# A change to a kernel

A Trainium2 kernel in raw Bass. Each change is traced through the code before it is run; then its result is given, and at the end why.

## The inputs

From the reference program:

~~~python
D_MODEL = 1024
BATCH = 1
SEQ = 4096
DEPTH = 1
CHUNK = 64
D_MIX = D_MODEL
ML_WIDTH = D_MIX // 2
ML_HEADS = 4
ML_HEAD_DIM = ML_WIDTH // ML_HEADS
SB_WIDTH = D_MIX - ML_WIDTH
SB_HEADS = 8
SB_HEAD_DIM = SB_WIDTH // SB_HEADS
CONV_K = 4
Q_BLOCK = 128
EPS = 1e-6
IN_SIZES = [2 * ML_WIDTH,
            ML_WIDTH,
            ML_WIDTH,
            ML_WIDTH,
            2 * ML_HEADS,
            SB_WIDTH,
            SB_WIDTH,
            SB_WIDTH,
            SB_WIDTH]
N_IN = sum(IN_SIZES)
IN_SPLITS = [int(s) for s in np.cumsum(IN_SIZES)[:-1]]
kernel_name = "hymba_mlstm_stickbreaking_layer"
_drawn_inputs = setup_inputs
def setup_inputs(seed: int = 0) -> dict:
    key = jax.random.key(seed)
    ks = jax.random.split(key, 14)
    f32 = jnp.float32
    x = jax.random.normal(ks[0], (BATCH, SEQ, D_MODEL), f32)
    c = jax.random.normal(ks[1], (BATCH, D_MODEL), f32)
    w_ada = jax.random.normal(ks[2], (D_MODEL, 3 * D_MODEL), f32) * (0.5 * D_MODEL ** -0.5)
    b_ada = 0.02 * jax.random.normal(ks[3], (3 * D_MODEL,), f32)
    g_pre = 1.0 + 0.02 * jax.random.normal(ks[4], (D_MODEL,), f32)
    w_in = jax.random.normal(ks[5], (D_MODEL, N_IN), f32) * (D_MODEL ** -0.5)
    b_igate = 0.1 * jax.random.normal(ks[6], (ML_HEADS,), f32)
    b_fgate = jnp.linspace(3.0, 6.0, ML_HEADS, dtype=f32) + 0.02 * jax.random.normal(ks[7], (ML_HEADS,), f32)
    conv_w = jax.random.normal(ks[8], (CONV_K, 2 * ML_WIDTH), f32) * (CONV_K ** -0.5)
    conv_b = 0.02 * jax.random.normal(ks[9], (2 * ML_WIDTH,), f32)
    g_ml_head = 1.0 + 0.02 * jax.random.normal(ks[10], (ML_HEADS, ML_HEAD_DIM), f32)
    w_out = jax.random.normal(ks[11], (D_MIX, D_MODEL), f32) * (D_MIX ** -0.5)
    g_post = 1.0 + 0.02 * jax.random.normal(ks[12], (D_MODEL,), f32)
    return {"x": x, "c": c, "w_ada": w_ada, "b_ada": b_ada, "g_pre": g_pre,
            "w_in": w_in, "b_igate": b_igate, "b_fgate": b_fgate,
            "conv_w": conv_w, "conv_b": conv_b, "g_ml_head": g_ml_head,
            "w_out": w_out, "g_post": g_post}
def setup_inputs(seed=0):
    import zlib
    import numpy as np
    out = dict(_drawn_inputs(seed))
    spreads = {}
    factors = {'g_pre': 6.729, 'b_igate': 200.0, 'conv_b': 172.073, 'g_ml_head': 94.355, 'g_post': 77.918}
    for name, (base, spread) in spreads.items():
        noise = np.random.default_rng([zlib.crc32(name.encode()), seed]).standard_normal(out[name].shape)
        drawn = base * np.exp(spread * noise) if base else spread * noise
        out[name] = __import__('jax').numpy.asarray(drawn.astype(out[name].dtype))
    for name, factor in factors.items():
        out[name] = (out[name] * factor).astype(out[name].dtype)
    return out
~~~

## The kernel

This version passes the check below. Parts that the changes do not touch are left out, as marked.

~~~python
import concourse.bass as bass
from concourse import mybir
from contextlib import ExitStack
F32 = mybir.dt.float32
F32R = mybir.dt.float32r
BF16 = mybir.dt.bfloat16
ALU = mybir.AluOpType
ACT = mybir.ActivationFunctionType
P = 128
D = 1024
S = 4096
KT = D // P
CH = 512
NCH = S // CH
TPC = CH // P
NT = S // P
MH, MD = 4, 128
SH, SD = 8, 64
EPS = 1e-6
K_SCALE = float(MD) ** -0.5
Z_SCALE = float(SD) ** -0.5
BIG = 1.0e30
# ... lines 23 to 28 left out
        self.first, self.reg, self.per = self.now, reg, per
# ... lines 30 to 32 left out
    def value(self, more=0):
# ... lines 34 to 42 left out
    pool.affine_select(out=tile, in_=tile, compare_op=ALU.not_equal, fill=1.0, base=0,
                       pattern=[[-1, P]], channel_multiplier=1).then_inc(sem, 1)
def norm_tiles(nc, ctx):
    sb = lambda n, s: ctx.enter_context(nc.sbuf_tensor("n_" + n, s, F32, side="right"))
# ... lines 47 to 54 left out
        last = pe.matmul(row, csil[:, k:k + 1], w[:, k], start=(k == 0), stop=(k == KT - 1))
    return last
def stage_modulate(nc, x, c, w_ada, b_ada, g_pre, kept):
    NB = 2 * D // CH
    csil, acol, shcol, xt, x_in = (kept[k] for k in ("csil", "acol", "shcol", "xt", "x_in"))
    with ExitStack() as ctx:
        sb = lambda n, s, d=F32: ctx.enter_context(nc.sbuf_tensor("n_" + n, s, d))
        sem = lambda n: ctx.enter_context(nc.semaphore("n_" + n))
# ... lines 63 to 65 left out
        bank = [ctx.enter_context(nc.psum_tensor(f"n_row{k}", [P, CH], F32)) for k in range(NB + 1)]
        small_in, w_in = sem("small_in"), [sem(f"w_in{b}") for b in range(NB)]
        csig_ready, csil_ready = sem("csig_ready"), sem("csil_ready")
        row_done, mrow_ready, col_done, col_ready = sem("row_done"), sem("mrow_ready"), sem("col_done"), sem("col_ready")
# ... lines 70 to 111 left out
def stage_norm(nc, x, w_ada, b_ada, g_post, w_in, kept, weights, hT_d, gg_d):
    csil, acol, shcol, xt, x_in = (kept[k] for k in ("csil", "acol", "shcol", "xt", "x_in"))
    wraw, whi, wlo = weights
    W = whi.shape[2]
    with ExitStack() as ctx:
        sb = lambda n, s, d=F32: ctx.enter_context(nc.sbuf_tensor("n_" + n, s, d, side="right"))
        sem = lambda n: ctx.enter_context(nc.semaphore("n_" + n))
        wgate = sb("wgate", [P, KT, CH])
        grow, gprow = sb("grow", [1, D]), sb("gprow", [1, D])
        ident = sb("ident", [P, P])
# ... lines 122 to 124 left out
        var, rt, r0, r1, r2, rr = (sb(n, [P, TPC]) for n in ("var", "rt", "r0", "r1", "r2", "rr"))
        hout = sb("hout", [P, 2, KT, CH])
        bank = [ctx.enter_context(nc.psum_tensor(f"n_bank{k}", [P, CH], F32)) for k in range(8)]
        small_in, gate_in, gate_in2 = sem("gsmall_in"), sem("gate_in"), sem("gate_in2")
        id_ready, gate_row, gate_done = sem("id_ready"), sem("gate_row"), sem("gate_done")
# ... lines 130 to 270 left out
CONV, SPLIT, VO, ZV, GATED = range(5)
# ... lines 272 to 278 left out
def stage_project(nc, w_in, b_igate, b_fgate, conv_w, conv_b, g_ml, weights, hT_d, out):
    NG = len(GROUPS)
    W = 1024
    with ExitStack() as ctx:
        sb = lambda n, s, d=F32: ctx.enter_context(nc.sbuf_tensor("p_" + n, s, d))
        ps = lambda n, s, d=F32: ctx.enter_context(nc.psum_tensor("p_" + n, s, d))
        sem = lambda n: ctx.enter_context(nc.semaphore("p_" + n))
        wraw, whi, wlo = weights
# ... lines 287 to 290 left out
        tail = sb("tail", [P, 8, 3])
        cw, cb = sb("cw", [P, 4, 8]), sb("cb", [P, 8])
        gml = sb("gml", [P, CH])
        gbias = sb("gbias", [8, 1])
        bank = [ps(f"bank{k}", [P, CH]) for k in range(8)]
# ... lines 296 to 530 left out
        def _(dve):
# ... lines 532 to 541 left out
            for g, (kind, cols) in enumerate(GROUPS):
# ... lines 543 to 547 left out
                with dve.Fori(0, NCH // 2) as i:
# ... lines 549 to 556 left out
                    for p in range(2):
# ... lines 558 to 563 left out
                        for b in range(banks(kind)):
# ... lines 565 to 607 left out
                            else:
                                dve.wait_ge(st_a[s], 16 * slot[s].up())
                                dve.tensor_copy(oa[:, s], bank[b][:]).then_inc(free[b], 1)
                            if b == split_after(kind):
                                dve.wait_ge(h_hi, got.up())
                                dve.tensor_tensor(hlo[:, 1 - p], hraw[:], hhi[:, 1 - p].bitcast(F32), ALU.subtract).then_inc(h_lo, 1)
                        if kind == CONV:
# ... lines 615 to 820 stand in the diff
            act.wait_ge(g_act, 1)
# ... lines 822 to 869 stand in the diff
                                     op0=ALU.min, op1=ALU.subtract).then_inc(g_dve, 1)
# ... lines 871 to 881 stand in the diff
            for h in range(MH):
                dve.tensor_tensor_scan(mlast_row[:, h], b_before[:, h], tops[:, h], 0.0, ALU.add, ALU.max).then_inc(g_dve, 1)
# ... lines 884 to 895 stand in the diff
            dve.tensor_tensor(xs[:].rearrange("p c h -> p h c"), cols["mprev"][:], mlast[:], ALU.subtract).then_inc(g_dve, 1)
            dve.wait_ge(g_pe, 4)
# ... lines 898 to 937 stand in the diff
        sb = lambda n, s, dt=F32: ctx.enter_context(nc.sbuf_tensor("m_" + n, s, dt))
        ps = lambda n, s, dt=F32: ctx.enter_context(nc.psum_tensor("mp_" + n, s, dt))
        sem = lambda n: ctx.enter_context(nc.semaphore("m_" + n))
        ggb = sb("ggb", [P, D])
        ident, maskb = sb("ident", [P, P]), sb("maskb", [P, P])
# ... lines 943 to 949 stand in the diff
        state = sb("state", [P, MH, VW])
        dneg, den, rden = (sb(n, [P, MH]) for n in ("dneg", "den", "rden"))
        hp, hf = sb("hp", [P, MH, MD]), sb("hf", [P, MH, MD])
        sq, sqy = sb("sq", [P, MH, MD], BF16), sb("sqy", [P, 2, CH], BF16)
        yt = sb("yt", [P, 2, CH])
        ss, sv, sl, s0, s1, s2, s3 = (sb(n, [P, MH]) for n in ("ss", "sv", "sl", "s0", "s1", "s2", "s3"))
        ys, yv, yl, y0, y1, y2, y3 = (sb(n, [P, 2]) for n in ("ys", "yv", "yl", "y0", "y1", "y2", "y3"))
        shi, slo = sb("shi", [P, 2, MH, P], F32R), sb("slo", [P, 2, MH, P], F32R)
        mhi, mlo = sb("mhi", [P, MH, P], F32R), sb("mlo", [P, MH, P], F32R)
        t_ps, s_ps = ps("t", [P, MH, P]), ps("s", [P, MH, P])
        n_ps = [ps(f"n{k}", [P, 2, VW]) for k in range(2)]
        u_ps = [ps(f"u{k}", [P, 2, VW]) for k in range(2)]
# ... lines 962 to 968 stand in the diff
        def after(eng, semaphore, value):
            if not isinstance(value, int) or value > 0:
                eng.wait_ge(semaphore, value)
        def over_chunks(eng, body, ahead):
            body(0, 0, 0)
            body(1, 0, 1)
            pairs = (NT - 2 - ahead) // 2
            with eng.Fori(0, pairs) as i:
# ... lines 977 to 981 left out
        def _(sp):
            def load(c, p):
                dst = [(qT, d["mlq"][c]), (kT, d["mlk"][c])]
                for tile, src in dst:
                    sp.dma_start(tile[:, p], src).then_inc(ch_in[p], 16)
                rows = slice(c * P, (c + 1) * P) if isinstance(c, int) else bass.ds(c * P, P)
                sp.dma_start(v[:, p, :, 0:MD], d["v"][rows, :].rearrange("t (h e) -> t h e", h=MH)).then_inc(ch_in[p], 16)
                sp.dma_start(so[:, p], d["so"][rows, :].rearrange("t (h e) -> t h e", h=MH)).then_inc(ch_in[p], 16)
                sp.dma_start(szg[:, p], d["szg"][rows, :].rearrange("t (h e) -> t h e", h=MH)).then_inc(ch_in[p], 16)
                sp.dma_start(mb[:, p], d["m"][:, rows].unsqueeze(0).to_broadcast([P, MH, P])).then_inc(ch_in[p], 16)
                sp.dma_start(sbt[:, p], d["hsb"][c].rearrange("(k p) t -> p k t", p=P)).then_inc(ch_in[p], 16)
                sp.dma_start(gz[:, p], d["sbz"][:, rows].rearrange("(k p) t -> p k t", p=P)).then_inc(ch_in[p], 16)
# ... lines 994 to 1000 stand in the diff
            sp.dma_start(ggb[:], gg_d.to_broadcast([P, D])).then_inc(e["c_in"], 16)
            def store(c, p):
                after(sp, e["fin_done"], c + 1)
                rows = slice(c * P, (c + 1) * P) if isinstance(c, int) else bass.ds(c * P, P)
                sp.sem_inc(e["held"], 1)
                sp.dma_start(y[0, rows, :], ot[:, p]).then_inc(out_st[p], 16)
            def body(c, half, p):
                last = isinstance(c, int) and c == NT - 1
# ... lines 1009 to 1012 left out
                    sp.sem_inc(e["held"], 1)
# ... lines 1014 to 1023 left out
        def _(pool):
# ... lines 1025 to 1027 left out
            pool.affine_select(out=maskb[:], in_=maskb[:], compare_op=ALU.is_ge, fill=BIG, base=0,
                               pattern=[[1, P]], channel_multiplier=-1).then_inc(e["const"], 1)
# ... lines 1030 to 1040 left out
            def add_x(c, loads, p):
                pool.wait_ge(x_in[p], 16 * loads)
                pool.wait_ge(e["o_done"], 2 * c + 2)
                pool.tensor_tensor(ot[:, p], ot[:, p], xt[:, p], ALU.add).then_inc(e["fin_done"], 1)
            over_chunks(pool, body, 0)
            for c in (NT - 2, NT - 1):
                add_x(c, NT // 2, c % 2)
# ... lines 1048 to 1058 stand in the diff
                for h in range(MH):
                    last = pe.transpose(t_ps[:, h], kT[:, p, h], ident[:])
                last.then_inc(e["k_tr"], 1)
                after(pe, e["pm_done"], c)
                for h in range(MH):
                    last = pe.matmul(s_ps[:, h], kT[:, p, h], qT[:, p, h], start=True, stop=True)
                last.then_inc(e["s_done"], 1)
            def project(ks, parts, nb):
                for k in ks:
                    hi, lo = parts[0][:, k % MH], parts[1][:, k % MH]
                    cc = slice(nb * CH, (nb + 1) * CH)
                    for q, (a, b) in enumerate(((hi, whi), (hi, wlo), (lo, whi))):
                        last = pe.matmul(y_ps[nb][:], a, b[:, k, cc], start=(k == MH and q == 0), stop=(k == MH - 1 and q == 2))
# ... lines 1072 to 1077 left out
            def turn_h(c):
                after(pe, e["hf_done"], MH * (c + 1))
                after(pe, e["kn_done"], MH * (c + 2 if not (isinstance(c, int) and c == NT - 1) else c + 1))
                for h in range(MH):
                    last = pe.transpose(t_ps[:, h], hf[:, h], ident[:])
# ... lines 1083 to 1087 left out
            def recur(c, p):
# ... lines 1089 to 1092 left out
                for h in range(MH):
                    dst = n_ps[h // 2][:, h % 2]
                    pe.matmul(dst, pm[:, h], v[:, p, h], start=(h % 2 == 0), stop=False, skip_group_check=True)
                    last = pe.matmul(dst, qs[:, h], state[:, h], start=False, stop=(h % 2 == 1), skip_group_check=True)
                last.then_inc(e["n_done"], 1)
                after(pe, e["kn_done"], MH * (c + 1))
                for h in range(MH):
                    last = pe.matmul(u_ps[h // 2][:, h % 2], kn[:, h], v[:, p, h], start=True, stop=True)
                last.then_inc(e["u_done"], 1)
            def body(c, half, p):
                turn_and_score(c, half, p)
                first = isinstance(c, int) and c == 0
# ... lines 1105 to 1119 left out
        def _(act):
# ... lines 1121 to 1137 left out
            def body(c, half, p):
                dyn = (lambda t, h: t[:, c, h:h + 1]) if isinstance(c, int) else (lambda t, h: t[:, bass.ds(c, 1), h])
                dynm = (lambda t, h: t[:, h, c:c + 1]) if isinstance(c, int) else (lambda t, h: t[:, h, bass.ds(c, 1)])
                after(act, e["k_tr"], c + 1)
                after(act, e["u_done"], c)
                act.sem_inc(e["held"], 1)
                for h in range(MH):
                    act.activation(kn[:, h], t_ps[:, h], ACT.Copy, scale=dyn(cols["wk"], h)).then_inc(e["kn_done"], 1)
                after(act, ch_in[p], 128 * half + 128)
                after(act, e["qs_done"], c)
                act.sem_inc(e["held"], 1)
                for h in range(MH):
                    act.activation(wq[:, h], mb[:, p, h], ACT.Exp, scale=-1.0, bias=dynm(cols["mprev"], h)).then_inc(e["wq_done"], 1)
                after(act, e["gap_done"], MH * (c + 1))
# ... lines 1152 to 1158 stand in the diff
                    split_h(c - 1)
                after(act, e["hp_done"], MH * (c + 1))
                after(act, e["sv_done"], c)
                for h in range(MH):
                    act.activation(sq[:, h], hp[:, h], ACT.Square, accum_out=ss[:, h:h + 1]).then_inc(e["sq_done"], 1)
# ... lines 1164 to 1178 left out
        def _(dve):
# ... lines 1180 to 1195 left out
            def norm_y(c, p, stored):
                after(dve, e["ysq_done"], 2 * c + 2)
                dve.tensor_tensor(y1[:, 0:1], ys[:, 0:1], ys[:, 1:2], ALU.add).then_inc(e["y_step"], 1)
                dve.wait_ge(e["y_step"], 5 * c + 1)
                dve.tensor_scalar(yv[:, 0:1], y1[:, 0:1], 1.0 / D, EPS, ALU.mult, ALU.add).then_inc(e["yv_done"], 1)
                after(dve, e["yr_done"], 2 * c + 2)
                newton(e["y_step"], 5 * c + 1, y0, yv, y1, y2, y3, 1)
                after(dve, out_st[p], stored)
                for nb in range(2):
# ... lines 1205 to 1221 stand in the diff
                                             op0=ALU.subtract, op1=ALU.max).then_inc(e["gap_done"], 1)
                if not isinstance(c, int) or c >= 2:
                    norm_y(c - 2, p, 16 * half)
                after(dve, e["dwt_done"], c + 1)
                after(dve, e["s_done"], c + 1)
                after(dve, e["n_done"], c)
                dve.tensor_tensor(pm[:], s_ps[:], dwt[:], ALU.mult).then_inc(e["pm_done"], 1)
# ... lines 1229 to 1265 left out
def program(nc, x, c, w_ada, b_ada, g_pre, w_in, b_igate, b_fgate, conv_w, conv_b, g_ml_head, w_out, g_post, y):
# ... lines 1267 to 1270 left out
    d = dict(mlq=scratch("mlq", NT, P, MH, P), mlk=scratch("mlk", NT, P, MH, P),
             v=scratch("v", S, 512), so=scratch("so", S, 512), szg=scratch("szg", S, 512),
             sbv=scratch("sbv", S + 1, 512), sbz=scratch("sbz", 512, S), gates=scratch("gates", 8, S),
             sqh=scratch("sqh", 512, S), sql=scratch("sql", 512, S), skh=scratch("skh", 512, S), skl=scratch("skl", 512, S),
             dw=scratch("dw", SH, NCH, P, TPC, SD), hsb=scratch("hsb", NT, 512, P), m=scratch("m", MH, S))
    with ExitStack() as ctx:
        with ExitStack() as first:
            kept = norm_tiles(nc, first)
            stage_modulate(nc, x, c, w_ada, b_ada, g_pre, kept)
            weights = [ctx.enter_context(nc.sbuf_tensor("p_" + n, [P, KT, D], dt)) for n, dt in (("wraw", F32), ("whi", F32R), ("wlo", F32R))]
# ... lines 1281 to 1283 left out
        cols = {k: ctx.enter_context(nc.sbuf_tensor("c_" + k, [P, NT, MH], F32)) for k in ("u", "wk", "decay", "floor")}
        cols["mprev"] = ctx.enter_context(nc.sbuf_tensor("c_mprev", [P, MH, NT], F32))
        wout_hi, wout_lo = (ctx.enter_context(nc.sbuf_tensor("c_" + k, [P, KT, D], F32R)) for k in ("wout_hi", "wout_lo"))
# ... lines 1287 to 1300 left out
~~~

## The check

Each version is built for the chip and then run in the instruction-level simulator with its race detector on. The run must end, and the outputs must be finite and agree with the reference within bounds. A version can fail by a data race, a semaphore race, a deadlock, NaN or inf, wrong values, a read of memory that it has not written, or a refusal by the build. The simulator fills memory that was never written with NaN and refuses most reads of bytes that still belong to an earlier tile.

## Change 1, to the kernel above

~~~diff
--- before.py
+++ after.py
@@ -615,206 +615,203 @@
                             conv_out(7)
                     leave([got, ur, cs, sg] + fulls + freed + slot + slot_b + rdy)
 def stage_attend(nc, d, cols, wout_hi, wout_lo, w_out):
-    STEPS = []
-    n = 0
-    for r in range(NCH):
-        for j in range(NCH - 1 - r, -1, -1):
-            STEPS += [(n, r, NCH - 1 - r, j, q) for q in range(TPC)]
-            n += 1
-    N = len(STEPS)
-    row_last = {r: max(k for k, s in enumerate(STEPS) if s[1] == r) for r in range(NCH)}
-    ZB, RB = TPC, 2
-    KB, PB = 2 * TPC, 3
-    TB = 2 * TPC
-    LEAD = 2 * TPC
-    NC = N // TPC
+    NP = SH // 2
+    QW = 2 * P
+    UNITS, LAST = [], {}
+    for hp in range(NP):
+        for cb in range(S // QW - 1, -1, -1):
+            row = hp * (S // QW) + (S // QW - 1 - cb)
+            for j in range(cb // 2, -1, -1):
+                LAST[row] = len(UNITS)
+                UNITS.append((hp, row, cb, j))
+    NU = len(UNITS)
+    ZB, RB = 4, 3
+    KB, PB, TB = 8, 3, 8
+    def diag(u):
+        return UNITS[u][3] == UNITS[u][2] // 2
+    def width(u, i):
+        return (UNITS[u][2] % 2 * 2 + i + 1) * P if diag(u) else CH
+    def blocks(u):
+        return UNITS[u][2] % 2 * 2 + 2 if diag(u) else TPC
+    def skip(u, kb):
+        return max(0, kb - UNITS[u][2] % 2 * 2) if diag(u) else 0
+    FIRST, OWNER = [], []
+    for u in range(NU):
+        FIRST.append(len(OWNER))
+        OWNER += [u] * blocks(u)
+    FIRST.append(len(OWNER))
     with ExitStack() as ctx:
         sb = lambda n, s, dt=F32: ctx.enter_context(nc.sbuf_tensor("a_" + n, s, dt))
         ps = lambda n, s, dt=F32: ctx.enter_context(nc.psum_tensor("a_" + n, s, dt))
         sem = lambda n: ctx.enter_context(nc.semaphore("a_" + n))
-        q_sb = sb("q", [P, S], F32R)
+        q_sb = sb("q", [P, 2, 2, CH], F32R)
         khi, klo = sb("khi", [P, S], F32R), sb("klo", [P, S], F32R)
-        dw = sb("dw", [P, NT, SD])
+        dw = sb("dw", [P, 2, NT, SD])
         keep = sb("keep", [P, KB, CH])
-        prod = sb("prod", [P, PB, TPC, CH])
+        prod = sb("prod", [P, PB, 4, CH])
         turned = sb("turned", [P, TB, CH])
         zeros = sb("zeros", [P, CH])
-        ident, identb, maskb = sb("ident", [P, P]), sb("identb", [P, P], BF16), sb("maskb", [P, P], BF16)
-        lowsum, osum = sb("lowsum", [SD, CH]), sb("osum", [SD, 2, CH])
-        ig, fg, soft, b, u, top, m = (sb(n, [P, P]) for n in ("ig", "fg", "soft", "b", "u", "top", "m"))
+        ident = sb("ident", [P, P])
+        osum = sb("osum", [P, 2, QW])
+        vrow, v_e = sb("vrow", [NT, SH * SD]), sb("v_e", [P, NP * NT])
+        ig, fg, soft, b, u_g, top, m = (sb(n, [P, P]) for n in ("ig", "fg", "soft", "b", "u", "top", "m"))
         ones, mcol_in = sb("ones", [P, P]), sb("mcol_in", [P, 1])
         b_before, tops, mlast_row, mprev_row = (sb(n, [1, MH, NT]) for n in ("b_before", "tops", "mlast_row", "mprev_row"))
         mlast, (xw, xs, xe, mcol) = sb("mlast", [P, MH, NT]), (sb(n, [P, NT, MH]) for n in ("xw", "xs", "xe", "mcol"))
         wout_raw = sb("wout_raw", [P, D])
         z = [ps(f"z{k}", [P, CH]) for k in range(ZB)]
         rt = [ps(f"rt{k}", [P, CH]) for k in range(RB)]
-        acc = [ps(f"acc{k}", [P, CH]) for k in range(2)]
-        const = sem("const")
+        acc = ps("acc", [P, QW])
+        const, v_in, ve_tr, ve_done = sem("const"), sem("v_in"), sem("ve_tr"), sem("ve_done")
         chunk_in = [sem(f"chunk_in{k}") for k in range(NCH)]
-        z_done, keep_done, scan_done = sem("z_done"), sem("keep_done"), sem("scan_done")
-        rt_done, turned_done, av_done = sem("rt_done"), sem("turned_done"), sem("av_done")
-        low_done, sum_done = sem("low_done"), sem("sum_done")
+        q_in = [sem("q_in0"), sem("q_in1")]
+        z_done, keep_done, mask_done, scan_done = sem("z_done"), sem("keep_done"), sem("mask_done"), sem("scan_done")
+        rt_done, turned_done, av_done, row_done = sem("rt_done"), sem("turned_done"), sem("av_done"), sem("row_done")
         o_st = [sem("o_st0"), sem("o_st1")]
-        held = sem("held")
         g_in, g_const, g_act, g_dve, g_pe, m_out = (sem(n) for n in ("g_in", "g_const", "g_act", "g_dve", "g_pe", "m_out"))
         wout_in, wout_step = sem("wout_in"), sem("wout_step")
         block = ctx.enter_context(nc.Block())
-        KEEP0, SCAN0, RT0, TURN0, AV0, SUM0 = ZB, KB, TPC * PB, RB, 2, 2
-        def lo_col(k):
-            _, _, c, j, q = STEPS[k]
-            return q * P if c == j else 0
-        def width(k):
-            _, _, c, j, q = STEPS[k]
-            return (q + 1) * P if c == j else CH
+        def after(eng, semaphore, value):
+            if value > 0:
+                eng.wait_ge(semaphore, value)
         @block.sync
         def _(sp):
-            def load_chunk(k, h):
-                t, hh = slice(k * CH, (k + 1) * CH), (slice(h * SD, (h + 1) * SD) if isinstance(h, int) else bass.ds(h * SD, SD))
-                by_turn = lambda ap: ap.rearrange("e (b two t) -> e b two t", two=2, t=P)
-                for part in range(2):
-                    for two in range(2):
-                        src = "sqh" if part == two else "sql"
-                        sp.dma_start(by_turn(q_sb[part * SD:(part + 1) * SD, t].bitcast(F32))[:, :, two], by_turn(d[src][hh, t])[:, :, two]).then_inc(chunk_in[k], 16)
-                for tile, part, src in ((khi, 0, "skh"), (khi, 1, "skh"), (klo, 0, "skl"), (klo, 1, "skl")):
-                    sp.dma_start(tile[part * SD:(part + 1) * SD, t].bitcast(F32), d[src][hh, t]).then_inc(chunk_in[k], 16)
-                sp.dma_start(dw[:, k * TPC:(k + 1) * TPC, :], d["dw"][h, k]).then_inc(chunk_in[k], 16)
+            def load_keys(hp, k):
+                t, rows = slice(k * CH, (k + 1) * CH), slice(hp * P, (hp + 1) * P)
+                sp.dma_start(khi[:, t].bitcast(F32), d["skh"][rows, t]).then_inc(chunk_in[k], 16)
+                sp.dma_start(klo[:, t].bitcast(F32), d["skl"][rows, t]).then_inc(chunk_in[k], 16)
+                for e in range(2):
+                    sp.dma_start(dw[:, e, k * TPC:(k + 1) * TPC, :], d["dw"][2 * hp + e, k]).then_inc(chunk_in[k], 16)
+            def load_queries(g):
+                hp, c = g // NCH, NCH - 1 - g % NCH
+                t, rows = slice(c * CH, (c + 1) * CH), slice(hp * P, (hp + 1) * P)
+                for part, src in enumerate(("sqh", "sql")):
+                    sp.dma_start(q_sb[:, g % 2, part].bitcast(F32), d[src][rows, t]).then_inc(q_in[g % 2], 16)
+            def store(row):
+                hp, cb = row // (S // QW), S // QW - 1 - row % (S // QW)
+                sp.wait_ge(row_done, row + 1)
+                sp.dma_start(d["hsb"][2 * cb:2 * cb + 2, hp * P:(hp + 1) * P, :].rearrange("j e t -> e j t"),
+                             osum[:, row % 2].rearrange("e (j t) -> e j t", j=2)).then_inc(o_st[row % 2], 16)
             for tile, row in ((fg, MH), (ig, 0)):
                 sp.dma_start(tile[:], d["gates"][row:row + MH, :].rearrange("h (c t) -> (h c) t", t=P)).then_inc(g_in, 16)
-            load_chunk(NCH - 1, 0)
-            for k in range(NCH - 2, -1, -1):
-                load_chunk(k, 0)
+            sp.dma_start(vrow[:], d["sbv"][1:S + 1, :].rearrange("(b r) e -> r b e", r=P)[P - 1]).then_inc(v_in, 16)
+            load_queries(0)
+            for k in range(NCH - 1, -1, -1):
+                load_keys(0, k)
+                if k == NCH - 1:
+                    load_queries(1)
             sp.dma_start(wout_raw[:], w_out[0:P, :]).then_inc(wout_in, 16)
             sp.wait_ge(g_dve, 14)
             sp.dma_start(d["m"].rearrange("h (c t) -> (h c) t", t=P), m[:]).then_inc(m_out, 16)
-            def head(h, last):
-                for r in range(NCH):
-                    c = NCH - 1 - r
-                    sp.wait_ge(sum_done, NCH * h + (r + 1 + SUM0))
-                    sp.sem_inc(held, 1)
-                    if not last:
-                        load_chunk(c, h + 1)
-                    hh = slice(h * SD, (h + 1) * SD) if isinstance(h, int) else bass.ds(h * SD, SD)
-                    sp.dma_start(d["hsb"][c * TPC:(c + 1) * TPC, hh, :].rearrange("j e t -> e j t"),
-                                 osum[:, r % 2].rearrange("e (j t) -> e j t", j=TPC)).then_inc(o_st[r % 2], 16)
-                if not last:
-                    sp.wait_ge(wout_step, 8 * h + 8)
-                    sp.sem_inc(held, 1)
-                    sp.dma_start(wout_raw[:], w_out[bass.ds((h + 1) * P, P), :]).then_inc(wout_in, 16)
-            with sp.Fori(0, SH - 1) as h:
-                head(h, False)
-            head(SH - 1, True)
+            for g in range(NP * NCH):
+                hp, c, row = g // NCH, NCH - 1 - g % NCH, 2 * g
+                if g + 2 < NP * NCH:
+                    sp.wait_ge(z_done, 4 * (LAST[row + 1] + 1))
+                    load_queries(g + 2)
+                store(row)
+                store(row + 1)
+                if hp + 1 < NP:
+                    load_keys(hp + 1, c)
+                if g % 4 == 3 and g // 4 + 1 < KT:
+                    sp.wait_ge(wout_step, 8 * (g // 4 + 1))
+                    sp.dma_start(wout_raw[:], w_out[(g // 4 + 1) * P:(g // 4 + 2) * P, :]).then_inc(wout_in, 16)
             for p in range(2):
-                sp.wait_ge(o_st[p], 16 * (SH * NCH // 2 + 1))
+                sp.wait_ge(o_st[p], 16 * NP * NCH)
             sp.wait_ge(m_out, 16)
         @block.gpsimd
         def _(pool):
             identity(pool, ident[:], const, 0)
             pool.memset(zeros[:], 0.0).then_inc(const, 1)
-            pool.memset(maskb[:], 0.0).then_inc(const, 1)
-            pool.wait_ge(const, 4)
-            pool.affine_select(out=maskb[:], in_=maskb[:], compare_op=ALU.is_gt, fill=-BIG, base=0,
-                               pattern=[[-1, P]], channel_multiplier=1).then_inc(const, 1)
-            pool.tensor_copy(identb[:], ident[:]).then_inc(const, 1)
             pool.memset(ones[:], 1.0).then_inc(g_const, 1)
             pool.memset(b_before[:], 0.0).then_inc(g_const, 1)
             pool.memset(mprev_row[:], 0.0).then_inc(g_const, 1)
-            with pool.Fori(0, SH) as h:
-                def split_w_out(part):
-                    cc = slice(part * (D // 4), (part + 1) * (D // 4))
-                    whi, wlo = wout_hi[:, bass.ds(h, 1), cc], wout_lo[:, bass.ds(h, 1), cc]
-                    raw = wout_raw[:, cc].unsqueeze(1)
+            def split_w_out(step):
+                k, part = step // 8, step % 8 // 2
+                cc = slice(part * (D // 4), (part + 1) * (D // 4))
+                whi, raw = wout_hi[:, k, cc], wout_raw[:, cc]
+                if step % 2 == 0:
+                    pool.wait_ge(wout_in, 16 * (k + 1))
                     pool.tensor_copy(whi, raw).then_inc(wout_step, 1)
-                    pool.wait_ge(wout_step, 8 * h + (2 * part + 1))
-                    pool.sem_inc(held, 1)
-                    pool.tensor_tensor(wlo, raw, whi.bitcast(F32), ALU.subtract).then_inc(wout_step, 1)
-                pool.wait_ge(wout_in, 16 * h + 16)
-                pool.sem_inc(held, 1)
-                for part in range(4):
-                    split_w_out(part)
+                else:
+                    pool.wait_ge(wout_step, step)
+                    pool.tensor_tensor(wout_lo[:, k, cc], raw, whi.bitcast(F32), ALU.subtract).then_inc(wout_step, 1)
+            for u in range(NU):
+                if not diag(u):
+                    continue
+                for i in range(2):
+                    w, at = width(u, i), (4 * u + 2 * i) % KB
+                    tail = keep[:, at:at + 2, w - P:w]
+                    pool.wait_ge(keep_done, 4 * u + 2 * i + 2)
+                    pool.affine_select(out=tail, in_=tail, compare_op=ALU.is_gt, fill=1.0, base=0,
+                                       pattern=[[0, 2], [-1, P]], channel_multiplier=1).then_inc(mask_done, 1)
+                split_w_out(UNITS[u][1])
         @block.tensor
         def _(pe):
-            pe.wait_ge(const, 6)
+            pe.wait_ge(const, 3)
+            pe.wait_ge(v_in, 16)
+            for hp in range(NP):
+                last = pe.transpose(rt[2][:, P + hp * NT:P + (hp + 1) * NT], vrow[:, hp * P:(hp + 1) * P], ident[0:NT, 0:NT])
+            last.then_inc(ve_tr, 1)
             pe.wait_ge(g_dve, 4)
-            pe.transpose(acc[0][0:1, 0:P], b[:, P - 1:P], ident[:])
-            pe.transpose(acc[0][0:1, P:2 * P], top[:, P - 1:P], ident[:]).then_inc(g_pe, 1)
-            pe.transpose(rt[0][:, 0:P], u[:], ident[:])
+            pe.transpose(z[0][0:1, 0:P], b[:, P - 1:P], ident[:])
+            pe.transpose(z[0][0:1, P:2 * P], top[:, P - 1:P], ident[:]).then_inc(g_pe, 1)
+            pe.transpose(rt[0][:, 0:P], u_g[:], ident[:])
             pe.transpose(z[3][:, 0:P], b[:], ident[:]).then_inc(g_pe, 1)
             pe.wait_ge(g_dve, 11)
             row = lambda t: t[:].rearrange("a h c -> a (h c)")
-            pe.matmul(acc[1][:, 2 * P:2 * P + 1], row(mprev_row), ones[0:1, 0:1], start=True, stop=True)
-            pe.matmul(acc[1][:, 0:P], ones[0:1, :], row(mprev_row), start=True, stop=True)
-            pe.matmul(acc[1][:, P:2 * P], ones[0:1, :], row(mlast_row), start=True, stop=True).then_inc(g_pe, 1)
+            pe.matmul(z[1][:, 2 * P:2 * P + 1], row(mprev_row), ones[0:1, 0:1], start=True, stop=True)
+            pe.matmul(z[1][:, 0:P], ones[0:1, :], row(mprev_row), start=True, stop=True)
+            pe.matmul(z[1][:, P:2 * P], ones[0:1, :], row(mlast_row), start=True, stop=True).then_inc(g_pe, 1)
             pe.wait_ge(g_dve, 14)
             pe.transpose(rt[1][:, 0:P], m[:], ident[:]).then_inc(g_pe, 1)
             pe.wait_ge(g_dve, 20)
-            pe.sem_inc(rt_done, RT0)
-            pe.sem_inc(av_done, AV0)
-            def scores_high(h, k):
-                n, r, c, j, q = STEPS[k % N]
-                if q == 0:
-                    pe.wait_ge(chunk_in[j], h * 144 + (144 if k < N else 288))
-                pe.wait_ge(keep_done, N * h + (k + 1))
-                w, bank = width(k % N), z[k % ZB]
-                t, s = c * CH + q * P, slice(j * CH, j * CH + w)
-                pe.matmul(bank[:, 0:w], q_sb[:, t:t + P], khi[:, s], start=True, stop=False)
-                if c == j:
-                    pe.matmul(bank[:, q * P:w], identb[:], maskb[:], start=False, stop=False)
-            def scores_low(n):
-                for q in range(TPC):
-                    k = TPC * n + q
-                    _, r, c, j, _ = STEPS[k % N]
-                    w, bank = width(k % N), z[k % ZB]
-                    t, s, e = c * CH + q * P, slice(j * CH, j * CH + w), slice(q % 2 * SD, (q % 2 + 1) * SD)
-                    pe.matmul(bank[:, 0:w], q_sb[e, t:t + P], klo[e, s], start=False, stop=True).then_inc(z_done, 1)
-            def head(h, last):
-                def turn(k):
-                    n, r, c, j, q = STEPS[k]
-                    if q == 0:
-                        pe.wait_ge(scan_done, N * h + (4 * n + 4 + SCAN0))
-                    pe.wait_ge(turned_done, N * h + (k + 1))
-                    for i in range(q if c == j else 0, TPC):
-                        last = pe.transpose(rt[k % RB][:, i * P:(i + 1) * P], prod[:, n % PB, i, q * P:(q + 1) * P], ident[:])
+            pe.wait_ge(ve_done, 1)
+            def scores(u):
+                hp, row, cb, j = UNITS[u]
+                g = row // 2
+                pe.wait_ge(q_in[g % 2], 32 * (g // 2 + 1))
+                pe.wait_ge(chunk_in[j], 64 * (hp + 1))
+                for i in range(2):
+                    at, w = 4 * u + 2 * i, width(u, i)
+                    after(pe, keep_done, at + 2 - ZB)
+                    t, s = (cb % 2 * 2 + i) * P, slice(j * CH, j * CH + w)
+                    for part, (qp, k) in enumerate(((0, khi), (1, khi), (0, klo))):
+                        for h in range(2):
+                            e = slice(h * SD, (h + 1) * SD)
+                            mm = pe.matmul(z[(at + h) % ZB][:, 0:w], q_sb[e, g % 2, qp, t:t + P], k[e, s], start=part == 0, stop=part == 2)
+                            if part == 2:
+                                mm.then_inc(z_done, 1)
+            def turn(u):
+                pe.wait_ge(scan_done, 4 * u + 4)
+                for kb in range(blocks(u)):
+                    k = FIRST[u] + kb
+                    after(pe, turned_done, k + 1 - RB)
+                    for h in range(2):
+                        for i in range(skip(u, kb), 2):
+                            last = pe.transpose(rt[k % RB][:, h * QW + i * P:h * QW + (i + 1) * P], prod[:, u % PB, 2 * i + h, kb * P:(kb + 1) * P], ident[:])
                     last.then_inc(rt_done, 1)
-                def weigh(n):
-                    _, r, c, j, _ = STEPS[TPC * n]
-                    if c == j:
-                        pe.wait_ge(sum_done, NCH * h + (r + 1))
-                    pe.wait_ge(turned_done, N * h + (TPC * n + TPC + TURN0))
-                    for pair in range(0, TPC, 2):
-                        for at in (0, CH // 2):
-                            for q in (pair, pair + 1):
-                                k = TPC * n + q
-                                lo = max(at, lo_col(k))
-                                if lo >= at + CH // 2:
-                                    continue
-                                rows = slice((q % 2) * SD, (q % 2 + 1) * SD)
-                                mm = pe.matmul(acc[r % 2][rows, lo:at + CH // 2], dw[:, j * TPC + q, :], turned[:, k % TB, lo:at + CH // 2],
-                                               start=(c == j and pair == 0 and at == 0), stop=(j == 0 and pair > 0), skip_group_check=True)
-                    mm.then_inc(av_done, 1)
-                for n in range(NC):
-                    ahead = not last or n + 2 < NC
-                    for q in range(TPC):
-                        turn(TPC * n + q)
-                        if ahead:
-                            scores_high(h, TPC * (n + 2) + q)
-                    if ahead:
-                        scores_low(n + 2)
-                    if n:
-                        weigh(n - 1)
-                weigh(NC - 1)
-            def lead_in():
-                for n in range(2):
-                    for q in range(TPC):
-                        scores_high(0, TPC * n + q)
-                    scores_low(n)
-            lead_in()
-            with pe.Fori(0, SH - 1) as h:
-                head(h, False)
-            head(SH - 1, True)
+            def weigh(u):
+                _, row, cb, j = UNITS[u]
+                if diag(u):
+                    after(pe, row_done, row)
+                pe.wait_ge(turned_done, FIRST[u + 1])
+                for kb in range(blocks(u)):
+                    for h in range(2):
+                        lo = skip(u, kb) * P
+                        last = pe.matmul(acc[h * SD:(h + 1) * SD, lo:], dw[:, h, j * TPC + kb, :], turned[:, (FIRST[u] + kb) % TB, h * QW + lo:(h + 1) * QW],
+                                         start=diag(u) and kb == 0, stop=j == 0 and kb == blocks(u) - 1, skip_group_check=True)
+                last.then_inc(av_done, 1)
+            scores(0)
+            scores(1)
+            for u in range(NU):
+                turn(u)
+                if u + 2 < NU:
+                    scores(u + 2)
+                if u:
+                    weigh(u - 1)
+            weigh(NU - 1)
         @block.scalar
         def _(act):
-            act.sem_inc(keep_done, KEEP0)
-            act.sem_inc(turned_done, TURN0)
             act.preload_act_table_set("natural_log_exp_and_others")
             act.wait_ge(g_in, 32)
             act.activation(soft[:], fg[:], ACT.Abs).then_inc(g_act, 1)
@@ -822,48 +819,49 @@
             act.activation(soft[:], soft[:], ACT.Exp, scale=-1.0).then_inc(g_act, 1)
             act.wait_ge(g_act, 2)
             act.activation(soft[:], soft[:], ACT.Ln, bias=1.0).then_inc(g_act, 1)
+            act.wait_ge(ve_tr, 1)
+            act.copy(v_e[:], rt[2][:, P:P + NP * NT]).then_inc(ve_done, 1)
             act.wait_ge(g_dve, 20)
             act.activation(cols["wk"][:], xw[:], ACT.Exp).then_inc(g_act, 1)
             act.activation(cols["decay"][:], xs[:], ACT.Exp).then_inc(g_act, 1)
             act.activation(cols["floor"][:], xe[:], ACT.Exp, scale=-1.0).then_inc(g_act, 1)
-            def gate_of(h, k):
-                w = width(k % N)
-                act.wait_ge(z_done, N * h + (k + 1))
-                act.wait_ge(scan_done, N * h + (k + 1))
-                act.activation(keep[:, k % KB, 0:w], z[k % ZB][:, 0:w], ACT.Sigmoid, scale=-Z_SCALE).then_inc(keep_done, 1)
-            def head(h, last):
-                def row_out(r):
-                    first = P if r == NCH - 1 else 0
-                    act.wait_ge(av_done, NC * h + (row_last[r] // TPC + 1 + AV0))
-                    act.wait_ge(sum_done, NCH * h + (r + SUM0))
-                    act.copy(lowsum[:, first:], acc[r % 2][SD:P, first:]).then_inc(low_done, 1)
-                for n in range(NC):
-                    for q in range(TPC):
-                        k = TPC * n + q
-                        t = lo_col(k)
-                        act.wait_ge(rt_done, N * h + (k + 1 + RT0))
-                        act.wait_ge(av_done, NC * h + (n + 1))
-                        act.copy(turned[:, k % TB, t:], rt[k % RB][:, t:]).then_inc(turned_done, 1)
-                        for r in range(NCH - 2):
-                            if row_last[r] + TPC + 1 == k:
-                                row_out(r)
-                    for q in range(TPC):
-                        if not last or n + 2 < NC:
-                            gate_of(h, TPC * (n + 2) + q)
-                row_out(NCH - 2)
-                row_out(NCH - 1)
-            for k in range(LEAD):
-                gate_of(0, k)
-            with act.Fori(0, SH - 1) as h:
-                head(h, False)
-            head(SH - 1, True)
+            def gates(u):
+                for s in range(4):
+                    at, w = 4 * u + s, width(u, s // 2)
+                    act.wait_ge(z_done, at + 1)
+                    after(act, scan_done, at + 1 - KB)
+                    act.activation(keep[:, at % KB, 0:w], z[at % ZB][:, 0:w], ACT.Sigmoid, scale=-Z_SCALE).then_inc(keep_done, 1)
+            def copies(u):
+                for kb in range(blocks(u)):
+                    k, lo = FIRST[u] + kb, skip(u, kb) * P
+                    act.wait_ge(rt_done, k + 1)
+                    if k >= TB:
+                        act.wait_ge(av_done, OWNER[k - TB] + 1)
+                    by_head = lambda t: t.rearrange("p (h q) -> p h q", h=2)[:, :, lo:] if lo else t
+                    act.copy(by_head(turned[:, k % TB]), by_head(rt[k % RB][:])).then_inc(turned_done, 1)
+            def row_out(u):
+                hp, row, cb, _ = UNITS[u]
+                if LAST[row] != u:
+                    return
+                act.wait_ge(av_done, u + 1)
+                after(act, o_st[row % 2], 16 * (row // 2))
+                for i in range(2):
+                    at = hp * NT + 2 * cb + i
+                    out = act.activation(osum[:, row % 2, i * P:(i + 1) * P], acc[:, i * P:(i + 1) * P], ACT.Identity, bias=v_e[:, at:at + 1])
+                out.then_inc(row_done, 1)
+            gates(0)
+            gates(1)
+            for u in range(NU):
+                if u >= 2:
+                    row_out(u - 2)
+                copies(u)
+                if u + 2 < NU:
+                    gates(u + 2)
+            row_out(NU - 2)
+            row_out(NU - 1)
         @block.vector
         def _(dve):
-            dve.sem_inc(scan_done, SCAN0)
-            dve.sem_inc(sum_done, SUM0)
-            for p in range(2):
-                dve.sem_inc(o_st[p], 16)
-            dve.wait_ge(const, 6)
+            dve.wait_ge(const, 3)
             dve.wait_ge(g_const, 3)
             dve.wait_ge(g_act, 3)
             dve.scalar_tensor_tensor(out=soft[:], in0=fg[:], scalar=0.0, in1=soft[:],
@@ -871,11 +869,11 @@
             dve.wait_ge(g_dve, 1)
             dve.tensor_tensor_scan(b[:], ones[:], soft[:], 0.0, ALU.mult, ALU.add).then_inc(g_dve, 1)
             dve.wait_ge(g_dve, 2)
-            dve.tensor_tensor(u[:], ig[:], b[:], ALU.subtract).then_inc(g_dve, 1)
+            dve.tensor_tensor(u_g[:], ig[:], b[:], ALU.subtract).then_inc(g_dve, 1)
             dve.wait_ge(g_dve, 3)
-            dve.tensor_tensor_scan(top[:], zeros[:, 0:P], u[:], -3.0e38, ALU.add, ALU.max).then_inc(g_dve, 1)
+            dve.tensor_tensor_scan(top[:], zeros[:, 0:P], u_g[:], -3.0e38, ALU.add, ALU.max).then_inc(g_dve, 1)
             dve.wait_ge(g_pe, 1)
-            sums, maxima = (acc[0][0:1, q * P:(q + 1) * P].rearrange("a (h c) -> a h c", h=MH) for q in range(2))
+            sums, maxima = (z[0][0:1, q * P:(q + 1) * P].rearrange("a (h c) -> a h c", h=MH) for q in range(2))
             dve.tensor_copy(b_before[:, :, 1:NT], sums[:, :, 0:NT - 1]).then_inc(g_dve, 1)
             dve.tensor_copy(tops[:], maxima).then_inc(g_dve, 1)
             dve.wait_ge(g_dve, 6)
@@ -884,12 +882,12 @@
             dve.wait_ge(g_dve, 10)
             dve.tensor_tensor(mprev_row[:, :, 1:NT], mlast_row[:, :, 0:NT - 1], b_before[:, :, 1:NT], ALU.add).then_inc(g_dve, 1)
             dve.wait_ge(g_pe, 3)
-            dve.tensor_copy(mcol_in[:], acc[1][:, 2 * P:2 * P + 1]).then_inc(g_dve, 1)
-            dve.tensor_copy(cols["mprev"][:], acc[1][:, 0:P].rearrange("p (h c) -> p h c", h=MH)).then_inc(g_dve, 1)
+            dve.tensor_copy(mcol_in[:], z[1][:, 2 * P:2 * P + 1]).then_inc(g_dve, 1)
+            dve.tensor_copy(cols["mprev"][:], z[1][:, 0:P].rearrange("p (h c) -> p h c", h=MH)).then_inc(g_dve, 1)
             dve.wait_ge(g_dve, 12)
             dve.tensor_scalar(m[:], top[:], mcol_in[:], None, ALU.max).then_inc(g_dve, 1)
             by_chunk = lambda t: t.rearrange("p (h c) -> p c h", h=MH)
-            dve.tensor_copy(mlast[:], acc[1][:, P:2 * P].rearrange("p (h c) -> p h c", h=MH)).then_inc(g_dve, 1)
+            dve.tensor_copy(mlast[:], z[1][:, P:2 * P].rearrange("p (h c) -> p h c", h=MH)).then_inc(g_dve, 1)
             dve.tensor_copy(cols["u"][:], by_chunk(rt[0][:, 0:P])).then_inc(g_dve, 1)
             dve.wait_ge(g_dve, 15)
             dve.tensor_tensor(xw[:], by_chunk(rt[0][:, 0:P]), mlast[:].rearrange("p h c -> p c h"), ALU.subtract).then_inc(g_dve, 1)
@@ -898,40 +896,20 @@
             dve.tensor_copy(mcol[:], by_chunk(rt[1][:, 0:P])).then_inc(g_dve, 1)
             dve.wait_ge(g_dve, 19)
             dve.tensor_tensor(xe[:], by_chunk(z[3][:, 0:P]), mcol[:], ALU.add).then_inc(g_dve, 1)
-            def scan(h, k):
-                n, r, c, j, q = STEPS[k % N]
-                n = k // TPC
-                w = width(k % N)
-                dve.wait_ge(keep_done, N * h + (k + 1 + KEEP0))
-                dve.wait_ge(rt_done, N * h + (TPC * (n - PB + 1) + RT0))
-                first = 1.0
-                if c != j:
-                    dve.wait_ge(scan_done, N * h + (k - 4 + 1 + SCAN0))
-                    first = prod[:, (n - 1) % PB, q, 0:1]
-                dve.tensor_tensor_scan(prod[:, n % PB, q, 0:w][:, ::-1], keep[:, k % KB, 0:w][:, ::-1], zeros[:, 0:w],
-                                       first, ALU.mult, ALU.add).then_inc(scan_done, 1)
-            def head(h, last):
-                def row_out(r):
-                    o = osum[:, r % 2]
-                    dve.wait_ge(low_done, NCH * h + (r + 1))
-                    dve.wait_ge(o_st[r % 2], h * (16 * NCH // 2) + 16 * (r // 2 + 1))
-                    first = P if r == NCH - 1 else 0
-                    if first:
-                        dve.tensor_copy(o[:, 0:first], acc[r % 2][0:SD, 0:first])
-                    dve.tensor_tensor(o[:, first:], acc[r % 2][0:SD, first:], lowsum[:, first:], ALU.add).then_inc(sum_done, 1)
-                for k in range(N):
-                    for r in range(NCH - 2):
-                        if row_last[r] + TPC + 1 == k:
-                            row_out(r)
-                    if not last or k + LEAD < N:
-                        scan(h, k + LEAD)
-                row_out(NCH - 2)
-                row_out(NCH - 1)
-            for k in range(LEAD):
-                scan(0, k)
-            with dve.Fori(0, SH - 1) as h:
-                head(h, False)
-            head(SH - 1, True)
+            for u in range(NU):
+                for s in range(4):
+                    at, i, w = 4 * u + s, s // 2, width(u, s // 2)
+                    if diag(u):
+                        dve.wait_ge(mask_done, 2 * UNITS[u][1] + i + 1)
+                        first = 1.0
+                    else:
+                        dve.wait_ge(keep_done, at + 1)
+                        dve.wait_ge(scan_done, at + 1 - 4)
+                        first = prod[:, (u - 1) % PB, s, 0:1]
+                    if u >= PB:
+                        dve.wait_ge(rt_done, FIRST[u - PB + 1])
+                    dve.tensor_tensor_scan(prod[:, u % PB, s, 0:w][:, ::-1], keep[:, at % KB, 0:w][:, ::-1], zeros[:, 0:w],
+                                           first, ALU.mult, ALU.add).then_inc(scan_done, 1)
 def stage_mix(nc, d, cols, x, whi, wlo, gg_d, y):
     VW = MD + 1
     with ExitStack() as ctx:
@@ -943,7 +921,7 @@
         qT, kT, mb = (sb(n, [P, 2, MH, P]) for n in ("qT", "kT", "mb"))
         v = sb("v", [P, 2, MH, VW])
         so, szg = sb("so", [P, 2, MH, MD]), sb("szg", [P, 2, MH, MD])
-        gz, vrow, v_e = sb("gz", [P, 2, MH, P]), sb("vrow", [NT, MH * P]), sb("v_e", [P, MH, NT])
+        gz = sb("gz", [P, 2, MH, P])
         sbt, xt, ot = sb("sbt", [P, 2, MH, P]), sb("xt", [P, 2, D]), sb("ot", [P, 2, D])
         gap, dwt = sb("gap", [P, MH, P]), sb("dwt", [P, MH, P])
         wq, qs, pm, kn = (sb(n, [P, MH, P]) for n in ("wq", "qs", "pm", "kn"))
@@ -962,7 +940,7 @@
         y_ps = [ps(f"y{k}", [P, CH]) for k in range(2)]
         names = ("const c_in k_tr s_done gap_done dwt_done wq_done qs_done pm_done kn_done n_done u_done "
                  "state_done den_step hp_done sq_done sv_done sr_done s_step hf_done h_tr mhi_done mlo_done shi_done slo_done "
-                 "v_in ve_tr ve_done gate_done held y_done yc_done ysq_done yv_done yr_done y_step o_done fin_done").split()
+                 "gate_done held y_done yc_done ysq_done yv_done yr_done y_step o_done fin_done").split()
         e = {n: sem(n) for n in names}
         ch_in, x_in, out_st = ([sem(f"{n}{p}") for p in range(2)] for n in ("ch_in", "x_in", "out_st"))
         block = ctx.enter_context(nc.Block())
@@ -994,7 +972,6 @@
             def load_x(c, p):
                 rows = slice(c * P, (c + 1) * P) if isinstance(c, int) else bass.ds(c * P, P)
                 sp.dma_start(xt[:, p], x[0, rows, :]).then_inc(x_in[p], 16)
-            sp.dma_start(vrow[:], d["sbv"][1:S + 1, :].rearrange("(b r) e -> r b e", r=P)[P - 1]).then_inc(e["v_in"], 16)
             load(0, 0)
             load_x(0, 0)
             load_x(1, 1)
@@ -1048,11 +1025,6 @@
         @block.tensor
         def _(pe):
             pe.wait_ge(e["const"], 5)
-            pe.wait_ge(e["v_in"], 16)
-            for k in range(MH):
-                last = pe.transpose(s_ps[:, k, 0:NT], vrow[:, k * P:(k + 1) * P], ident[0:NT, 0:NT])
-            last.then_inc(e["ve_tr"], 1)
-            pe.wait_ge(e["ve_done"], 1)
             def turn_and_score(c, half, p):
                 after(pe, ch_in[p], 128 * half + 128)
                 after(pe, e["mlo_done"], c - 1)
@@ -1152,7 +1124,7 @@
                 after(act, e["pm_done"], c)
                 act.activation(dwt[:], gap[:], ACT.Exp, scale=-1.0).then_inc(e["dwt_done"], 1)
                 after(act, e["y_done"], 2 * (c - 1))
-                after(act, e["gate_done"], MH * (c + 1))
+                after(act, e["gate_done"], c + 1)
                 act.copy(shi[:, p], sbt[:, p]).then_inc(e["shi_done"], 1)
                 first = isinstance(c, int) and c == 0
                 if not first:
@@ -1205,17 +1177,11 @@
                     cc = slice(nb * CH, (nb + 1) * CH)
                     dve.scalar_tensor_tensor(out=ot[:, p, cc], in0=yt[:, nb], scalar=y3[:, 0:1], in1=ggb[:, cc],
                                              op0=ALU.mult, op1=ALU.mult).then_inc(e["o_done"], 1)
-            after(dve, e["ve_tr"], 1)
-            dve.tensor_copy(v_e[:], s_ps[:, :, 0:NT]).then_inc(e["ve_done"], 1)
-            dve.wait_ge(e["ve_done"], 1)
             def body(c, half, p):
                 dyn = (lambda t, h: t[:, c, h:h + 1]) if isinstance(c, int) else (lambda t, h: t[:, bass.ds(c, 1), h])
-                dynm = (lambda t, h: t[:, h, c:c + 1]) if isinstance(c, int) else (lambda t, h: t[:, h, bass.ds(c, 1)])
                 first = isinstance(c, int) and c == 0
                 after(dve, ch_in[p], 128 * half + 128)
-                for k in range(MH):
-                    dve.scalar_tensor_tensor(out=sbt[:, p, k], in0=sbt[:, p, k], scalar=dynm(v_e, k), in1=gz[:, p, k],
-                                             op0=ALU.add, op1=ALU.mult).then_inc(e["gate_done"], 1)
+                dve.tensor_tensor(sbt[:, p], sbt[:, p], gz[:, p], ALU.mult).then_inc(e["gate_done"], 1)
                 after(dve, e["dwt_done"], c)
                 for h in range(MH):
                     dve.scalar_tensor_tensor(out=gap[:, h], in0=mb[:, p, h], scalar=dyn(cols["u"], h), in1=maskb[:],
~~~

### Trace

1. The hunks in order.
- `stage_attend` setup: `STEPS` becomes `UNITS` (head pair, row, 256-query block `cb`, key chunk `j`). `q`, `dw`, `osum`, `vrow`, `v_e` change or appear. PSUM is 4 `z`, 3 `rt`, 1 `acc`.
- sync: `load_keys`, `load_queries`, `store`, paced `w_out` loads.
- gpsimd: the mask moves to `keep` (`mask_done`), and the w_out split is unrolled.
- tensor: `vrow` transposes, gate scratch in `z[0]`/`z[1]`, `scores`/`turn`/`weigh`.
- scalar: `v_e`, `gates`, `copies`, `row_out`.
- vector: gate reads from `z`, unrolled scans.
- `stage_mix`: the `v_e` path is removed, and `gate_done` counts 1 per chunk.

2. Sizes. Each `hp` has 2*(1+...+8) = 72 units, so NU = 288 over 64 rows. PSUM: 4+3+1 = 8 banks, with `acc` filling half of its bank. SBUF: `q` -8 KiB, `dw` +8, `identb`/`maskb` -0.5, `lowsum` -2, `osum` -2, `vrow` and `v_e` +2.5. Net -2 KiB, so space is not in question.

3. Constants. `identity` gives 2 (the old code waited for 4 after it and two memsets), and zeros gives 1; `wait_ge(const, 3)` matches. The four `vrow` transposes write `rt[2]` columns 128..255. ACT reads them after `ve_tr`, and PE waits `ve_done` before scores. Could ACT read its own `v_e` stale in `row_out`? `gates` waits `z_done`, and PE issued those matmuls after `ve_done`; ordered. The gate reads of `z[0]`, `z[1]`, `z[3]`, `rt[0]`, `rt[1]` all lie before `wait_ge(g_dve, 20)`.

4. Scores. `at=4u+2i`; heads go to banks `at%4` and `(at+1)%4`. `keep_done >= at-2` means slots at-4 and at-3 were read. Head 0 uses rows 0-63 and head 1 rows 64-127, in different banks. The Trainium skill's PSUM page forbids different row tiles in one bank at once; here the banks differ. The terms are hi*hi, lo*hi, hi*lo, each K=64 with both operands on the same partitions. The sum is the old three-term one.

5. Masking. The old fill -BIG in z gives sigmoid(+large) = 1; the new fill is 1.0 under the same p > col test on the last 128 columns. The pattern `[[0,2],[-1,P]]` fits `keep[:, at:at+2, w-P:w]`. For u=0, cb=15: i=0 has w=384, i=1 has w=512. Pool waits `keep_done` 4u+2i+2, covering both heads. Diagonal units come once per row in row order, so `mask_done >= 2*row+i+1` is exact.

6. Scans. `keep` reuse: `scan_done >= at-7` frees slot at-8. `prod` reuse: `rt_done >= FIRST[u-2]` means unit u-3 was turned. The carry `prod[(u-1)%3, s, 0:1]` needs `scan_done >= at-3`, which is the wait. On a diagonal the write over `prod` of unit u-3 follows its last DVE reader (unit u-2): the `keep_done` behind `mask_done` required `scan_done >= at-7`, which covers that reader.

7. Turn and copies. cb even has 2 blocks with skips 0,1; cb odd has 4 with skips 0,0,0,1. Does any transpose read unwritten `prod`? i=0 on cb=15 has width 384, and block 3 is skipped for it. `by_head` copies only the same columns and `weigh` reads only from `lo`. `rt` reuse waits `turned_done >= k-2`. `turned` reuse waits for the owner of k-8. The two previous units hold at most 8 blocks, and for every k in unit u that owner is at most u-2. `weigh(u-2)` precedes `turn(u)`, so no cycle forms.

8. Weigh. The first matmul per head starts at column 0 and covers all 256 columns; head 0 clears quadrants 0,1 and head 1 clears 2,3. With one `acc`, can the next row overwrite it before it is read? `after(pe, row_done, row)` blocks the diagonal. `row_out(L)` is at ACT trip L+2, before `copies(L+2)`, and needs `weigh(L)` from PE trip L+1. PE needs the result only at trip L+2's `weigh(L+1)`. It advances.

9. Values. The sum telescopes to the v row ending each query block. `vrow` takes `sbv` rows 128b+128, and the bias column is `hp*NT+2*cb+i` with both heads on 128 partitions. `store` writes `hsb[2cb:2cb+2, hp*P:...]`, the former layout, so `stage_mix` needs only the multiply by `gz`.

10. Loads. Query slot g%2 is refilled after `z_done >= 4*(LAST[2g+1]+1)`, when group g is scored; `q_in` 32 per load matches `32*(g//2+1)`. Chunk c serves only rows with cb//2 >= c, so after both rows of group c are finished `load_keys(hp+1,c)` overwrites nothing live. `chunk_in` is 4*16 = 64 per pair. At g=7, chunk 0 loads after `row_done` 16. PE asks for it eight units into the next pair, while `row_out` of row 15 needs only about two units beyond its own. The shortest case, groups of 4 and 2 units, still has its queries requested ahead.

11. Output slots and w_out. Row r waits `o_st >= 16*(r//2)`, the stores of rows r-2 and earlier. The final 16*32 matches 32 stores per slot. Pool at row 8 masks first, then waits for the second w_out load, which follows `row_done` 8. ACT must reach trip LAST[7]+2 for it, needing row 8's diagonal scan but not row 9's, which is four units later (cb=7 has 4 units). At rows 16, 24, ..., 56 the new row has 8 or 4 units, so the same holds. Loads total 1+7 = 8; `wout_step` reaches 64.

12. `stage_mix`. ACT waits `gate_done >= c+1`, matching one increment. The removed DVE wait on `ve_tr` also ordered `maskb` behind PE's `const` 5. Does DVE have its own wait before the first `gap`? Those lines (1180-1195) are left out, as are the sync waits that refill `gz` and `sbt`. No printed line uses an old `gate_done` multiple. Both places stay open and neither shows a fault. Removing PE's `ve_done` wait leaves `s_ps` with no earlier reader.

13. No printed line yields a fault. The riskiest new access is the single `acc` bank shared across rows, closed by `after(pe, row_done, row)` with ACT's `wait_ge(av_done, u + 1)`. The remaining risk is the lost transitive `const` order in `stage_mix`, which would be a race if no hidden wait exists. The forecast is that the version passes.

Verdict before the run: it passes the check (chance of passing: 80 in 100).

### Result

The version passed the check. It also gave the right result on a Trainium2 chip.

## Why change 1 passed

A near version failed with a data race:

~~~text
PsumBankConflict: PSUM bank conflict (core 0): Activation READ(a_acc) and the earlier PE WRITE(a_acc) both use PSUM bank 7, partitions 0-31, and nothing orders them: the earlier instruction is PE instruction #7795 and engine Activation is only synchronized with PE instructions through #7780.
Prior Instruction I-7050 :  PE Matmult out=[dt.float32@a_acc_set+384:[[512, 64], [1, 128]]] in=[dt.float32@a_turned_set+640:[[4096, 128], [1, 128]], dt.float32@a_dw_set+1856:[[4096, 128], [1, 64]]] start_tensor_calc=False stop_tensor_calc=False tile_size=(128, 64) tile_position=(0, 0) 
[cut]
~~~

From that version to this one:

~~~diff
--- before.py
+++ after.py
@@ -662,5 +662,5 @@
         z = [ps(f"z{k}", [P, CH]) for k in range(ZB)]
         rt = [ps(f"rt{k}", [P, CH]) for k in range(RB)]
-        acc = ps("acc", [P, 2, QW])
+        acc = ps("acc", [P, QW])
         const, v_in, ve_tr, ve_done = sem("const"), sem("v_in"), sem("ve_tr"), sem("ve_done")
         chunk_in = [sem(f"chunk_in{k}") for k in range(NCH)]
@@ -794,10 +794,10 @@
                 _, row, cb, j = UNITS[u]
                 if diag(u):
-                    after(pe, row_done, row - 1)
+                    after(pe, row_done, row)
                 pe.wait_ge(turned_done, FIRST[u + 1])
                 for kb in range(blocks(u)):
                     for h in range(2):
                         lo = skip(u, kb) * P
-                        last = pe.matmul(acc[h * SD:(h + 1) * SD, row % 2, lo:], dw[:, h, j * TPC + kb, :], turned[:, (FIRST[u] + kb) % TB, h * QW + lo:(h + 1) * QW],
+                        last = pe.matmul(acc[h * SD:(h + 1) * SD, lo:], dw[:, h, j * TPC + kb, :], turned[:, (FIRST[u] + kb) % TB, h * QW + lo:(h + 1) * QW],
                                          start=diag(u) and kb == 0, stop=j == 0 and kb == blocks(u) - 1, skip_group_check=True)
                 last.then_inc(av_done, 1)
@@ -848,12 +848,12 @@
                 for i in range(2):
                     at = hp * NT + 2 * cb + i
-                    out = act.activation(osum[:, row % 2, i * P:(i + 1) * P], acc[:, row % 2, i * P:(i + 1) * P], ACT.Identity, bias=v_e[:, at:at + 1])
+                    out = act.activation(osum[:, row % 2, i * P:(i + 1) * P], acc[:, i * P:(i + 1) * P], ACT.Identity, bias=v_e[:, at:at + 1])
                 out.then_inc(row_done, 1)
             gates(0)
             gates(1)
             for u in range(NU):
-                copies(u)
                 if u >= 2:
                     row_out(u - 2)
+                copies(u)
                 if u + 2 < NU:
                     gates(u + 2)
~~~

The easiest place to break is the `acc` bank at a row change: PE's next diagonal `weigh` starts writing while ACT's `row_out` may still be reading the last row. Two lines keep it right. `after(pe, row_done, row)` holds PE until every earlier row has been read out, and ACT's `wait_ge(av_done, u + 1)` holds that read until the row's last `weigh` has completed.

The near version gave alternate rows two halves of one bank and waited only `row_done, row - 1`. Its message shows the PE write at `a_acc_set+384`, that is half 1, column 128. The `dw` offset 1856 is block 29, so j=7, kb=1, head 0. That fits row 1 (cb=14), k=33, `turned` slot 1. For row 1 the wait value was 0, so no wait was issued. The read is likely `row_out` of row 0 in half 0, since the message does not give its columns.

The deciding rule is in both the message and the Trainium skill's PSUM page: different engines must be ordered per bank and 32-partition quadrant, so disjoint columns do not help.

The new wait does not deadlock. `row_out(L)` needs `weigh(L)` from PE trip L+1, while PE waits only at trip L+2. By the same count the older order of `copies` and `row_out` would not deadlock either (not run).

The trace in hindsight. Step 8 decided it: it asked whether the next row could overwrite `acc` before the read, and closed that with `after(pe, row_done, row)`. Step 13 named the same access as the riskiest. The counts that hold include 288 units, the net -2 KiB, the turned owner of at most u-2, `mask_done` at 2*row+i+1, and `wout_step` 64. Step 12's doubt about `maskb` rests on left-out DVE lines. The pass shows that the race detector found no unordered access there, but not which line orders it. The count of 2 for `identity` in step 3 was inferred from the old wait of 4, as one of its increments is not printed.

To carry over. When a change puts a PSUM accumulator into one bank for successive rows, check that the writer waits for the previous row's read by another engine. Separate column halves of that bank do not replace the wait.
